# A change to a kernel

A Trainium2 kernel in Tile. Each change is traced through the code before it is run; then its result is given, and at the end why.

## The inputs

From the reference program:

~~~python
D_MODEL = 1024
BATCH = 1
SEQ = 256
DEPTH = 2
CTX_LEN = 256
GRID_W = 64
A_HEADS = 4
A_HEAD_DIM = 64
A_WIDTH = A_HEADS * 2 * A_HEAD_DIM
G_HEADS = 4
G_KEY_DIM = 128
G_VAL_DIM = 128
G_QK_WIDTH = G_HEADS * G_KEY_DIM
G_V_WIDTH = G_HEADS * G_VAL_DIM
CONV_K = 5
CHUNK = 64
N_EXPERTS = 16
N_GROUPS = 4
EXPERTS_PER_GROUP = N_EXPERTS // N_GROUPS
TOP_K = 2
GROUP_SCORE_TOPK = 2
D_EXPERT = 512
MOE_BLOCK = 256
Q_BLOCK = 128
ROPE_BASE = 10000.0
EPS = 1e-6
IN_SIZES = (A_WIDTH, A_WIDTH, A_WIDTH, 2 * G_QK_WIDTH + G_V_WIDTH, G_V_WIDTH, 2 * G_HEADS, 2 * G_HEADS, 2 * D_MODEL)
IN_OFFSETS = tuple(sum(IN_SIZES[:i + 1]) for i in range(len(IN_SIZES) - 1))
N_IN = sum(IN_SIZES)
kernel_name = 'hybrid_diffattn_gdn_moe_dit'
~~~

The reference program's inputs, by name, type and shape:

~~~text
x: float32 [1, 256, 1024]
c: float32 [1, 1024]
ctx: float32 [1, 256, 1024]
c_ctx: float32 [1024]
mod_w: float32 [2, 1024, 6144]
mod_b: float32 [2, 6144]
w_in: float32 [2, 1024, 5648]
conv_w: float32 [2, 5, 1536]
lam_q1: float32 [2, 64]
lam_k1: float32 [2, 64]
lam_q2: float32 [2, 64]
lam_k2: float32 [2, 64]
subln_g: float32 [2, 128]
a_log: float32 [2, 2, 4]
dt_bias: float32 [2, 2, 4]
onorm_g: float32 [2, 128]
w_pa: float32 [2, 512, 1024]
w_pb: float32 [2, 512, 1024]
w_o: float32 [2, 1024, 1024]
ln1_g: float32 [2, 1024]
ln1_b: float32 [2, 1024]
router_w: float32 [1024, 16]
router_b: float32 [16]
w_exp1: float32 [2, 16, 1024, 512]
w_exp3: float32 [2, 16, 1024, 512]
w_exp2: float32 [2, 16, 512, 1024]
ln2_g: float32 [2, 1024]
ln2_b: float32 [2, 1024]
~~~

## The kernel

This version passes the check below. Parts that the changes do not touch are left out, as marked.

~~~python
import math
from collections import deque
from contextlib import ExitStack
import numpy as np
import concourse.bass as bass
import concourse.tile as tile
from concourse import mybir
from concourse._compat import with_exitstack
F32 = mybir.dt.float32
F32R = mybir.dt.float32r
BF = mybir.dt.bfloat16
I32 = mybir.dt.int32
AF = mybir.ActivationFunctionType
OP = mybir.AluOpType
AX = mybir.AxisListType
PSUM = bass.MemoryType.PSUM
DRAM = bass.MemoryType.DRAM
D = 1024
NTOK = 512
SEQ_LAT = 256
# ... lines 21 to 28 stand in the diff
SHARED = {"raw": "page", "hl": "page", "xp": "page"}
C_BF = ("triS", "iota1", "capA", "capP")
PRIO = {"0ab": 2.106, "0att": 5.949, "0atte": 5.963, "0attend0": 3.942, "0attend1": 2.095, "0attw0": 3.982, "0attw1":
# ... lines 32 to 36 left out
        3.724, "0hp": 0.2, "0inv0": 1.917, "0inv1": 1.411, "0mfree": 5.339, "0normk": 3.059, "0normq": 2.248, "0o":
# ... lines 38 to 47 left out
def const_layout():
    p = np.arange(128)
    r, c = p[:, None], p[None, :]
    blk = {}
# ... lines 52 to 58 left out
    pos = np.where(a[:, None] == 0, rows[None, :], cols[None, :]).astype(f)
    ang = (pos * inv[fr][:, None]).astype(f)
    blk["cos"] = np.cos(ang)
    blk["sin"] = np.where(half[:, None] == 0, -np.sin(ang), np.sin(ang))
    blk["triF"] = (r <= c)
    blk["triB"] = (r >= c)
    blk["triS"] = (r < c)
    blk["iota1"] = np.broadcast_to(c + 1, (128, 128))
    blk["capA"] = np.where(r > c, 0, BIG)
    blk["capP"] = np.concatenate([np.where(c >= r, 0, -BIG), np.where(c <= r, 0, -BIG)], 1)
    q = p % 32
    blk["sel2"] = (q[:, None] == np.arange(2)[None, :])
# ... lines 71 to 76 stand in the diff
    for k, v in blk.items():
        off[k] = (n, v.shape[1])
        n += v.shape[1]
    arr = np.concatenate([np.asarray(v, np.float32) for v in blk.values()], 1)
    return off, np.ascontiguousarray(arr)
C_OFF, C_ARR = const_layout()
def shaped(ap, dims):
    if len(dims) == 1:
        return ap
    names = [chr(97 + i) for i in range(len(dims))]
    return ap.rearrange(f"p ({' '.join(names)}) -> p {' '.join(names)}",
                        **{k: d for k, d in zip(names[:-1], dims[:-1])})
def bc(ap, n):
    return ap[:, :, None].to_broadcast([128, ap.shape[1], n])
def width(ap):
    return math.prod(ap.shape[1:])
# ... lines 93 to 95 left out
    def v(self, *dims, o=0):
        return shaped(self.tile[:, o:o + math.prod(dims)], dims)
    def r(self, *dims, o=0):
        return self.v(*dims, o=o).bitcast(F32R)
class Event:
    def __init__(self, name=""):
        self.on, self.name = False, name
class Op:
    __slots__ = ("opts", "outs", "ins", "ready", "nbytes", "pen", "rows")
    def __init__(self, opts, outs, ins, nbytes=0, pen=0.0):
        self.opts, self.outs, self.ins, self.nbytes, self.pen = opts, outs, ins, nbytes, pen
# ... lines 107 to 110 left out
        self.gen, self.prio, self.name = gen, prio, name
# ... lines 112 to 115 left out
class Scheduler:
# ... lines 117 to 122 left out
        self.slots = {}
        self.limit, self.count = {}, {}
        self.strands = []
        self.cur = None
# ... lines 127 to 133 left out
        self.slots[kind] = [list(range(n)), width_]
# ... lines 135 to 153 left out
        key = self.phys.get(name, name)
# ... lines 155 to 184 left out
        key, a, b = self.spans(ap)
# ... lines 186 to 192 left out
    def rec(self, opts, outs, ins, nbytes=0, pen=0.0):
        if self.cur is None:
            opts[0][2]()
            return
        self.cur.q.append(Op(opts, outs, ins, nbytes, pen))
    def then(self, f):
        if self.cur is None:
            f()
        else:
            self.cur.q.append(f)
    def free(self, *bufs):
        for b in bufs:
            self.then(lambda b=b: self.give(b))
    def set(self, ev):
        def f():
            ev.on = True
        self.then(f)
    def spawn(self, gen, prio, name=""):
# ... lines 211 to 322 left out
def tile_kernel(ctx, tc, x_in, c_in, ctx_in, cctx_in, mod_w, mod_b, w_in, conv_w, lam_q1, lam_k1, lam_q2,
# ... lines 324 to 326 left out
    V, S, G, PE = nc.vector, nc.scalar, nc.gpsimd, nc.tensor
    ctx.enter_context(tc.manual_schedule())
    sb = ctx.enter_context(tc.tile_pool(name="sb", bufs=1))
# ... lines 330 to 342 left out
    SC = Scheduler(make)
# ... lines 344 to 349 left out
        return SC.phys.get(ap.tensor.name, "")[:1] == ("bank",)
    def aps(*xs):
        return [x for x in xs if x is not None and not isinstance(x, (int, float))]
    def mm(o, a, b, start, stop, beside=False):
        n = max(width(b), 16)
        t = n / 2400 if b.dtype == BF or (b.dtype == F32R and n >= 256) else n / 600
        if beside:
            t = 0.0
        elif b.dtype == F32:
            t = max(t, width(a) / 1200)
        SC.rec([("PE", max(t, 0.022) + 0.003,
                 lambda: PE.matmul(o, a, b, start=start, stop=stop, skip_group_check=True))], [o], [a, b])
    def mm3(o, a, b, start, stop):
# ... lines 363 to 368 stand in the diff
    def dve(n, ps, r=1.0):
        return 0.065 + n * 0.00104 * (1.0 if ps else r) + (0.06 if ps else 0.0)
    def acte(n, ps):
        return (0.05 if ps else 0.093) + n * 0.000834
    def act(o, a, f=AF.Copy, bias=0.0, scale=1.0, accum_out=None):
        if f == AF.Copy and (not isinstance(bias, float) or not isinstance(scale, float)):
            f = AF.Identity
        k = {} if accum_out is None else {"accum_out": accum_out}
        SC.rec([("ACT", acte(width(o), in_psum(a)), lambda: S.activation(o, a, f, bias=bias, scale=scale, **k))],
               aps(o, accum_out), aps(a, bias, scale))
    def cpy(o, a):
        SC.rec([("ACT", acte(width(o), in_psum(a)), lambda: S.activation(o, a, AF.Copy, bias=0.0, scale=1.0)),
                ("DVE", dve(width(o), in_psum(a), 0.5), lambda: V.tensor_copy(o, a))], [o], [a], pen=1.0)
    def tt(o, a, b, op, e="DVE"):
        opts = [("DVE", dve(width(o), in_psum(a) or in_psum(b)), lambda: V.tensor_tensor(out=o, in0=a, in1=b, op=op)),
                ("POOL", 0.1 + width(o) * 0.00218, lambda: G.tensor_tensor(out=o, in0=a, in1=b, op=op))]
        SC.rec({"DVE": opts[:1], "POOL": opts[1:], "ANY": opts}[e], [o], [a, b])
# ... lines 386 to 391 left out
    def ts(o, a, s1, op0, s2=None, op1=None):
        if op1 is None:
            f = lambda: V.tensor_scalar(o, a, s1, None, op0=op0)
        else:
            f = lambda: V.tensor_scalar(o, a, s1, s2, op0=op0, op1=op1)
        SC.rec([("DVE", dve(width(o), in_psum(a), 0.5), f)], [o], aps(a, s1, s2))
# ... lines 398 to 401 left out
    def stt(o, a, s, b, op0, op1, accum_out=None):
        k = {} if accum_out is None else {"accum_out": accum_out}
        SC.rec([("DVE", dve(width(o), in_psum(a) or in_psum(b)),
                 lambda: V.scalar_tensor_tensor(o, a, s, b, op0=op0, op1=op1, **k))],
               aps(o, accum_out), aps(a, s, b))
    def vcopy(o, a):
        SC.rec([("DVE", dve(width(o), in_psum(a), 0.5), lambda: V.tensor_copy(o, a))], [o], [a])
    def vset(o, x, e="DVE"):
        eng = V if e == "DVE" else G
        SC.rec([(e, dve(width(o), False, 0.5), lambda: eng.memset(o, x))], [o], [])
    def reduce(o, a, op, **k):
        SC.rec([("DVE", dve(width(a), in_psum(a)), lambda: V.tensor_reduce(out=o, in_=a, axis=AX.X, op=op, **k))],
               [o], [a])
    def recip(o, a):
        SC.rec([("DVE", dve(width(o), False), lambda: V.reciprocal(o, a))], [o], [a])
    def dma(o, a, q="SP"):
        eng = {"SP": nc.sync, "POOL": G, "ACT": S}[q]
        SC.rec([(q, 1.0 if q == "POOL" else 0.45 if q == "SP" else 0.1, lambda: eng.dma_start(o, a))], [o], [a],
               nbytes=4 * math.prod(o.shape))
    def dram(t, off, ap):
        return bass.AP(tensor=t.tensor, offset=t.offset + off, ap=ap)
    def split(h, lo, a):
        cpy(h, a)
        tt(lo, a, h.bitcast(F32), OP.subtract)
# ... lines 426 to 428 left out
        for _ in range(3):
# ... lines 430 to 442 left out
    K = {}
# ... lines 444 to 456 left out
        K[k] = cb[:, o:o + n] if k in C_BF else cf[:, o - nbf:o - nbf + n]
# ... lines 458 to 463 left out
    ones_bf = sb.tile([128, 128], BF, name="ones_bf")
    V.memset(ones_bf, 1.0)
# ... lines 466 to 468 left out
    rw = sb.tile([128, 8, 32], F32, name="rw")
    V.memset(rw, 0.0)
    rb = sb.tile([128, 16], F32, name="rb")
# ... lines 472 to 479 stand in the diff
    def add(key, k, n, sp, t, off, rs, ks, n_uses=1):
        raw_ev[key] = Event(f"raw{key}")
        halves = [] if sp is None else [0] if sp == "" else [0, 1]
        dims = (k, n // 2) if sp == "n" else (k // 2, n) if sp == "k" else (k, n)
        for p in halves:
            shapes[key, p], uses[key, p], parts_ev[key, p] = dims, n_uses, Event(f"parts{key}{p}")
        if ks == n:
            src = dram(t, off, [[rs, 128], [1, k * n]])
        else:
            src = dram(t, off, [[rs, 128], [ks, k], [1, n]])
# ... lines 490 to 495 stand in the diff
                continue
            b = yield "raw"
            dma(b.v(math.prod(dims)) if flat else b.v(*dims), src)
            raw_p[key] = b
            SC.set(raw_ev[key])
    def splitter():
        for key, _, sp, dims, _, halves in stream:
            if sp is None:
                continue
# ... lines 505 to 507 left out
            for p in halves:
                w = yield "hl"
                src = b.v(k, n)
                if sp == "n":
                    src = src[:, :, p * (n // 2):(p + 1) * (n // 2)]
                elif sp == "k":
                    src = src[:, p * (k // 2):(p + 1) * (k // 2), :]
# ... lines 515 to 519 left out
    def wget(key, p=0):
        yield parts_ev[key, p]
        return [parts[key, p].r(*shapes[key, p], o=o) for o in (0, 1024)]
    def wdone(key, p=0):
        def f():
            uses[key, p] -= 1
            if not uses[key, p]:
                SC.give(parts.pop((key, p)))
        SC.then(f)
    NI = w_in.shape[2]
    def add_win(l, key, c0, n=256, sp="n", n_uses=1):
# ... lines 531 to 539 left out
    def win(l, *keys):
        for key in keys:
            if key == "ab":
                add_win(l, ("ab",), 3584, 16, "")
            elif key[0] == "p":
                half = int(key[-1])
                add((l, key[:2], half), 4, 512, "n", w_pa if key[1] == "a" else w_pb, l * 512 * D + half * 512, D,
                    128 * D, 2)
# ... lines 548 to 563 stand in the diff
    PLAN = """0m3 0ab 0m0 0m2 0m1 0gk0 0gk1 0gv0 0gv1 0qa0 0qa1 1m3 1m11 0ka0 0m4 0ka1 0gq0 0gq1 0m5 0va0 0va1
        0m10 0z0 0m9 0z1 0ga0 0m6 0m7 0pb0 0ga1 0ga2 0m8 0ga3 0gb0 0gb1 0gb2 0gb3 0pa0 0pa1 0pb1 0wo 0m11
        1m2 1m1 0moe 0end 1m0 1m8 1gq0 1gq1 1m4 1ab 1gk0 1m5 1m7 1gk1 1gv0 1gv1 1m6 1qa0 1qa1 1m9 1ka0 1ka1
        1va0 1va1 1ga2 1z0 1ga0 1ga1 1gb3 1z1 1gb0 1ga3 1gb1 1pa0 1gb2 1pa1 1pb0 1pb1 1wo 1m10 1moe 1end"""
    for w in PLAN.split():
# ... lines 569 to 571 left out
        elif w == "moe":
            moe_units(l)
        elif w == "end":
            stream.append((l, None, None, None, None, None))
        elif w[0] == "m":
            mods(l, int(w[1:]))
        else:
            win(l, w)
    def limits(raw, hl, xp=0):
# ... lines 581 to 589 stand in the diff
    mod_ev = {}
    for key in mod_order:
        mod_ev[key] = Event(f"mod{key}")
    def start():
        b, w, w2 = yield ("bank", "tiny", "tiny")
        vset(csil, 0.0)
        b0, th = b.v(64), w.v(16)
        tr(b0[:, :48], cr.v(512)[:48, :128], ident[:48, :48])
# ... lines 598 to 612 left out
    def modulation(ly):
        yield csil_ev
        for l, i in mod_order:
# ... lines 616 to 619 left out
            bk = b.v(512)
            for r in range(2):
                yield raw_ev[(l, "mod", i, r)]
                W = raw_p.pop((l, "mod", i, r))
# ... lines 624 to 629 left out
            part = pt_.v(512)
# ... lines 631 to 633 left out
            if kind < 2:
                bk = b.v(4, 2)
# ... lines 636 to 639 left out
            else:
# ... lines 641 to 643 left out
                bk = b.v(512)
# ... lines 645 to 658 left out
    def new_layer(l):
        Y = Layer()
        Y.l, Y.last = l, l == 1
        Y.n0 = 256 if l else 0
        Y.ntk = 512 - Y.n0
        Y.tiles = (2, 3) if l else (0, 1, 2, 3)
        Y.streams = (0,) if l else (0, 1)
# ... lines 666 to 672 stand in the diff
        if l == 1:
            return x_dram[(t - 2) * 128:(t - 1) * 128, :]
        return dram(ctx_in if t < 2 else x_in, (t % 2) * 128 * D, [[D, 128], [1, D]])
    def load_x(Y):
        Y.x = yield ("page", "page")
        yield raw_ev[0, "mod", 2, 1]
        for t in range(4):
            dma(Y.x[t // 2].v(2, D)[:, t % 2, :], x_src(0, t))
            SC.set(Y.x_ev[t])
    def vectors(Y):
# ... lines 683 to 689 stand in the diff
        vv = vb.v(512)
        dma(vv[:60, 0:128], dram(conv_w, l * 7680, [[128, 60], [1, 128]]), "POOL")
        dma(vv[60:61, 0:128], dram(subln_g, l * 128, [[128, 1], [1, 128]]), "POOL")
        dma(vv[61:62, 0:128], dram(onorm_g, l * 128, [[128, 1], [1, 128]]), "POOL")
        for i, t in enumerate((lam_q1, lam_k1, lam_q2, lam_k2)):
            dma(vv[:, 128 + 64 * i:192 + 64 * i], dram(t, l * 64, [[0, 128], [1, 64]]), "POOL")
        dma(vv[:, 384:392], dram(a_log, l * 8, [[0, 128], [1, 8]]), "POOL")
        dma(vv[:, 392:400], dram(dt_bias, l * 8, [[0, 128], [1, 8]]), "POOL")
        tr(b.v(62), vv[:62, 0:128], ident[:62, :62])
# ... lines 699 to 706 left out
        Y.cw = cw
        Y.sub_c, Y.on_c = cb2.v(32)[:, 28:29], cb2.v(32)[:, 29:30]
# ... lines 709 to 713 left out
        Y.nlam = vv[:, 402:403]
        tt(Y.nlam, lam[:, 1:2], lam[:, 0:1], OP.subtract)
        ts(Y.nlam, Y.nlam, -lam_init, OP.add)
        Y.nega = vv[:, 404:412]
        act(Y.nega, vv[:, 384:392], AF.Exp)
        ts(Y.nega, Y.nega, -1.0, OP.mult)
        Y.dtb = vv[:, 392:400]
        SC.set(Y.vec_ev)
    def h_pages(Y):
        Y.hH = yield ("page", "page")
        Y.hL = yield ("page", "page")
# ... lines 725 to 763 left out
    def proj_T(Y, b, W, n0, m=128):
# ... lines 765 to 770 left out
        Y.kqp = kq
        Y.ktb, Y.vtb = yield ("page", "page")
        Y.gb, s0, s1 = yield ("t5", "t5", "t5")
        Y.Sb = (s0, s1)
        Y.kq = lambda hd: kq[hd // 2].v(2, 4, 2, 128)[:, hd % 2]
        Y.ktok, Y.vtok = Y.ktb.v(4, 4, 128), Y.vtb.v(4, 4, 128)
        Y.gv = Y.gb.v(16, 32)
        Y.rn = Y.gv[:, 12:14, 0:16].rearrange("p k (t h) -> p k t h", t=4)
        Y.sqb = yield "bank"
        Y.sqs = Y.sqb.v(2, 4, 4)
        SC.set(Y.gdn_ev)
    def conv_worker(Y, jobs):
# ... lines 783 to 785 left out
        while jobs:
            part, hd = jobs.pop(0)
            key = (l, ("gq", "gk", "gv")[part], hd // 2)
            W = yield from wget(key, hd % 2)
# ... lines 790 to 797 left out
            src, th_ = b.v(2, 256)[:, s0:], b.v(512)[:, s0 * 256:]
# ... lines 799 to 824 left out
    def norms(Y, part):
# ... lines 826 to 828 left out
        w, w2 = yield ("tiny", "tiny")
        o = 8 if Y.last and part == 0 else 0
        sq, z = w.v(16)[:, o:], w2.v(16)[:, o:]
# ... lines 832 to 855 left out
    def decay_gates(Y):
# ... lines 857 to 860 left out
        W = yield from wget((l, "ab"))
# ... lines 862 to 874 left out
        X, U, Z2, Z3, SP, BETA, GC, EGC, GT, EGL, KD_, NBE = (g8(i) for i in range(12))
        Y.KB, Y.BETA, Y.GC, Y.EGC, Y.EGL, Y.KD, Y.NBE = X, BETA, GC, EGC, EGL, KD_, NBE
# ... lines 877 to 898 left out
        bk = b.v(64)
# ... lines 900 to 926 left out
        Y.pA, Y.pU = {}, {}
        Y.pA[0], Y.pU[0] = yield ("page", "page")
        SC.set(Y.pt_ev[0])
        SC.set(Y.pu_ev[0])
        Y.pA[1] = yield "page"
        SC.set(Y.pt_ev[1])
        Y.pU[1] = yield "page"
# ... lines 934 to 936 left out
    def build(Y, t):
# ... lines 938 to 944 left out
        for d in range(2):
            A = cell(Y.pA, t, d)
# ... lines 947 to 977 left out
        Y.di[si] = yield "t5"
# ... lines 979 to 984 left out
    def double(Y, groups):
        for t, d in groups:
# ... lines 987 to 989 left out
            A, Um = cell(Y.pA, t, d), cell(Y.pU, t, d)
            wt = yield "t5"
# ... lines 992 to 1173 left out
        Y.ybp = yield parts_pages(Y)
# ... lines 1175 to 1180 left out
        ot = Y.oa[:, t]
# ... lines 1182 to 1197 left out
    def silu_z(Y):
# ... lines 1199 to 1206 left out
        for hd in range(4):
            key = (Y.l, "z", hd // 2)
            W = yield from wget(key, hd % 2)
# ... lines 1210 to 1220 left out
        Y.qab, Y.kab, Y.vab = yield ("page", "page", "page")
        Y.qT, Y.kT, Y.va = Y.qab.v(4, Y.ntk), Y.kab.v(4, 512), Y.vab.v(4, 512)
        Y.att_n = 0
        SC.set(Y.att_ev)
    def att_worker(Y, jobs):
        yield Y.att_ev
        l = Y.l
        while jobs:
            key, i = jobs.pop(0)
            yield Y.h_ev[1]
            if key == "va":
                c, i = divmod(i, 4)
                W = yield from wget((l, key, c))
# ... lines 1234 to 1245 left out
            else:
                dst, m0 = (Y.qT, Y.n0) if key == "qa" else (Y.kT, 0)
                W = yield from wget((l, key, i // 2), i % 2)
# ... lines 1249 to 1264 left out
    def attend(Y, jobs):
# ... lines 1266 to 1269 left out
        while jobs:
# ... lines 1271 to 1275 left out
            p0, p1, ob = yield ("t5", "t5", "t5")
# ... lines 1277 to 1319 left out
        Y.yap = yield parts_pages(Y)
# ... lines 1321 to 1335 left out
    def gates(Y, br):
# ... lines 1337 to 1340 left out
        Y.mt[br] = yield pages_for(Y, 8)
        for i in range(8):
            W = yield from wget((l, "g" + br, i // 2), i % 2)
# ... lines 1344 to 1354 left out
    def merge(Y):
        l, ntk = Y.l, Y.ntk
        yield Y.ya_ev
        for br in ("a", "b"):
# ... lines 1359 to 1368 left out
            for i in range(8):
                W = yield from wget((l, "p" + br, i // 4), (i % 4) // 2)
# ... lines 1371 to 1390 left out
        Y.xt = yield ("page",) * (Y.ntk // 256)
        Y.xt = [Y.xt[0]] * (3 - len(Y.xt)) + list(Y.xt[1:])
        for t in Y.tiles:
            dma(Y.xt[t // 2].v(2, D)[:, t % 2], x_src(Y.l, t))
        Y.gr = yield "page"
# ... lines 1396 to 1398 left out
    def out_proj(Y):
# ... lines 1400 to 1402 left out
        for hf in range(2):
            W = []
            for i in (2 * hf, 2 * hf + 1):
                w = yield from wget((l, "wo", i))
                w2 = yield from wget((l, "wo", i), 1)
# ... lines 1408 to 1427 left out
        Y.lnb = yield ("t5", "t5", "t5", "t5")
# ... lines 1429 to 1431 left out
        Y.mr = {}
# ... lines 1433 to 1445 left out
        Y.sco = yield "bank"
        SC.set(Y.rows_ev)
    def moe_in(Y, i):
# ... lines 1449 to 1453 left out
        for hf in range(2):
# ... lines 1455 to 1466 left out
        bs = yield "bank"
        hbs = []
        for hf in range(2):
            hb, hc, b = yield ("t5", "t5", "bank")
# ... lines 1471 to 1508 left out
    def route(Y):
        l, nt = Y.l, len(Y.tiles)
        yield Y.wo_ev[3, 1]
        Y.ysp = yield "page"
# ... lines 1513 to 1519 left out
        Y.rt, rt2 = yield ("t5", "t5")
        def r16(i):
            return shaped(Y.rt.v(8, 64)[:, i, :nt * 16], (nt, 16))
        SC_, SEL, T1, T2, OH1, OH2, RK = (r16(i) for i in range(7))
# ... lines 1524 to 1529 left out
        def g4v(i):
            return shaped(rt2.v(16, 16)[:, i, :nt * 4], (nt, 4))
# ... lines 1532 to 1542 left out
        def first_max(o, v, n, pf, scratch):
# ... lines 1544 to 1547 left out
            reduce(col, scratch, OP.max)
            tt(o, scratch, cb3, OP.is_equal)
        first_max(M1, GS, 4, K["pref"], M3)
        ts(M1, M1, 1.0, OP.subtract, BIG, OP.mult)
        S4 = SEL.rearrange("p t (g b) -> p t g b", g=4)
        tt(S4, S4, M1[:, :, :, None].to_broadcast([128, nt, 4, 4]), OP.add)
        first_max(OH1, SEL, 16, K["pref"], T1)
        stt(SEL, OH1, -4.0 * BIG, SEL, OP.mult, OP.add)
        first_max(OH2, SEL, 16, K["pref"], T1)
# ... lines 1557 to 1597 stand in the diff
            tt(T1, oh, SC_, OP.mult)
            reduce(wts[:, :, i], T1, OP.add)
        wsum = g4v(10)[:, :, 0]
# ... lines 1601 to 1628 stand in the diff
            o, idx = Y.xs[e % 4], Y.toks_i[:, e:e + 1]
            SC.rec([("POOL", 1.1, lambda o=o, idx=idx: G.indirect_dma_start(
                out=o, out_offset=None, in_=h_dram, in_offset=bass.IndirectOffsetOnAxis(ap=idx, axis=0),
                bounds_check=nt * 128 - 1, oob_is_err=False))], [o], [idx, h_dram], nbytes=512 * 1024)
# ... lines 1633 to 1753 stand in the diff
                for s_ in Y.scat:
                    tc.declare_no_dep(st.ins, s_.ins, reason="rows of another expert")
# ... lines 1756 to 1781 stand in the diff
        yield Y.scat_ev
        Y.yp = yield ("page", "page")
        small, b0, b1, b2 = yield ("t5", "bank", "bank", "bank")
        SC.then(lambda: further_blocks(Y, small, (b0, b1, b2)))
        SC.free(small, b0, b1, b2, Y.ysp)
        SC.set(Y.over_ev)
    def further_blocks(Y, small, obk):
        l, nt = Y.l, len(Y.tiles)
        sv = small.v(512)
        rkc, cdx = sv[:, 0:nt], sv[:, 4:8]
        rhx = shaped(sv[:, 8:12].bitcast(BF), (4, 2))
        oh = shaped(sv[:, 128:384].bitcast(BF), (4, 128))
# ... lines 1794 to 1800 stand in the diff
                V.tensor_copy(rhx[:, :nt, :], Y.rh[:, :, bass.ds(e, 1), :].rearrange("p t o k -> p t (o k)"))
                def wload(src, k, i):
                    v = src[l, bass.ds(e, 1)].rearrange("o (p k) f -> p (o k) f", k=k)
# ... lines 1804 to 1810 stand in the diff
                        ts(oh[:, i, :], K["iota1"], rkc[:, i:i + 1], OP.is_equal)
                        mm(obk[0].v(2), oh[:, i, :], rhx[:, i, :], i == 0, i == nt - 1)
                    V.tensor_copy(cdx[:, 0:2], obk[0].v(2))
                    stt(cdx[:, 0:1], cdx[:, 0:1], 1024.0, cdx[:, 1:2], OP.add, OP.add)
                    V.tensor_copy(cdx[:, 1:2].bitcast(I32), cdx[:, 0:1])
                    ts(cdx[:, 2:3].bitcast(I32), cdx[:, 1:2].bitcast(I32), 1, OP.arith_shift_right)
                    V.memset(xsv, 0.0)
                    G.indirect_dma_start(out=xsv, out_offset=None, in_=h_dram,
                                         in_offset=bass.IndirectOffsetOnAxis(ap=cdx[:, 2:3].bitcast(I32), axis=0),
# ... lines 1820 to 1845 left out
    ln_ev = Event("lncols")
    def ln_columns():
        cr, b = yield ("t5", "bank")
        dma(cr.v(512)[:8, :128], dram(ln2_g, 0, [[128, 8], [1, 128]]), "POOL")
        dma(cr.v(512)[8:16, :128], dram(ln2_b, 0, [[128, 8], [1, 128]]), "POOL")
        tr(b.v(16), cr.v(512)[:16, :128], ident[:16, :16])
        vcopy(lncols, b.v(16))
# ... lines 1853 to 1859 stand in the diff
        rows(Y.lnb2.v(2, D)[:, 1], ln2_b, Y.l)
        for s in Y.streams:
            yield from mod_rows(Y.gr2.v(2, D)[:, s], Y.l, 5, s)
        SC.set(Y.crows_ev)
    def clear(Y):
        yield Y.gdn_done_ev
        zt = yield "t5"
        vset(zt.v(512), 0.0)
# ... lines 1868 to 1872 left out
    def combine(Y, Z, pair):
# ... lines 1874 to 1885 left out
        xs = []
# ... lines 1887 to 1943 left out
    def open_layer(Y):
        R4, R2 = range(4), range(2)
        Y.q_ev = Event("q")
        Y.pt_ev = [Event(f"pt{i}") for i in R2]
        Y.pu_ev = [Event(f"pu{i}") for i in R2]
        Y.blk_ev = [Event(f"blk{i}") for i in R4]
        Y.inv_ev = [Event(f"inv{i}") for i in R2]
        for n in ("u", "p", "step"):
            setattr(Y, n + "_ev", {(t, d): Event(f"{n}{t}{d}") for t in R4 for d in R2})
        for n in ("o", "fin", "sc", "comb"):
            setattr(Y, n + "_ev", [Event(f"{n}{t}") for t in R4])
        Y.att_t = [Event(f"att{t}") for t in R4]
        jobs2 = [(k, i) for k in ("qa", "ka", "va") for i in range(8 if k == "va" else 4)]
# ... lines 1957 to 1963 stand in the diff
        Y.sel_ev, Y.dy_ev = ({e: Event(f"{n}{e}") for e in DIRECT} for n in ("sel", "dy"))
        Y.hp, Y.hp_ev = {}, [Event(f"hp{t}") for t in R4]
        Y.conv_ev = {(p, h): Event(f"conv{p}{h}") for p in range(3) for h in range(4)}
        Y.scat = []
        Y.wo_ev = {(t, h): Event(f"wo{t}{h}") for t in R4 for h in R2}
        Y.wob = {}
        def sp(gen, prio, name):
            return SC.spawn(gen, PRIO.get(f"{Y.l}{name}", prio), name)
# ... lines 1972 to 2011 left out
        Y.mt = {}
        Y.g_ev = {(b, i): Event(f"g{b}{i}") for b in "ab" for i in range(8)}
# ... lines 2014 to 2030 left out
        Y.pairs = ((0, 1),) if Y.last else ((2, 3), (0, 1))
# ... lines 2032 to 2036 left out
    A, B = new_layer(0), new_layer(1)
# ... lines 2038 to 2046 left out
    B.prev = A
# ... lines 2048 to 2050 left out
    B.x = A.xt
# ... lines 2052 to 2057 left out
def kernel(**inputs):
# ... lines 2059 to 2063 left out
    for name in _INS + ['consts']:
        a = C_ARR if name == 'consts' else np.ascontiguousarray(inputs[name])
        arrays[f"in_{name}_dram"] = a
        args.append(nc.dram_tensor(f"in_{name}_dram", a.shape, mybir.dt.from_np(a.dtype), kind="ExternalInput").ap())
    for i, (shape, dtype) in enumerate(_OUTS):
        dt = mybir.dt.from_np(np.dtype(dtype))
        args.append(nc.dram_tensor(f"out_{i}_dram", shape, dt, kind="ExternalOutput").ap())
# ... lines 2071 to 2074 left out
~~~

## The check

Each version is built for the chip and then run in the instruction-level simulator with its race detector on. The run must end, and the outputs must be finite and agree with the reference within bounds. A version can fail by a data race, a semaphore race, a deadlock, NaN or inf, wrong values, a read of memory that it has not written, or a refusal by the build. The simulator fills memory that was never written with NaN and refuses most reads of bytes that still belong to an earlier tile. Tile gives a tile its slot at its first write; tiles of one tag take their slots in the order in which the code first writes them, while other ready work may be reordered; a deadlock over slots is found when the kernel is built.

## Change 1, to the kernel above

~~~diff
--- before.py
+++ after.py
@@ -21,8 +21,15 @@
 EPS = 1e-6
 ALPHA = 4.0 ** 0.25
 NEXP = 16
-DIRECT = (14, 15)
 CAP = 128
+N_WIDE = 8
+BUNDLES = ((0, 1), (1, 1), (8, 2), (2, 1), (3, 1), (10, 2), (4, 1), (5, 1), (12, 2), (6, 1), (7, 1), (14, 2))
+N_STATIC = 2
+NT = len(BUNDLES)
+DIRECT = (NT - 1,)
+def slot0(q):
+    p = BUNDLES[q][0]
+    return CAP * p - CAP // 2 * max(0, p - N_WIDE)
 BIG = 1.0e30
 G_MIN = -120.0
 N_PAGE, N_T5, N_TINY, N_BANK = 20, 16, 14, 8
@@ -71,6 +78,9 @@
     blk["selR"] = (q[:, None] == np.arange(16)[None, :])
     blk["neg16"] = np.where(q < 16, -1.0, 0.0)[:, None]
     blk["p2"] = (2 * p)[:, None]
+    blk["prior"] = np.broadcast_to((15 - np.arange(16) + 1e5 * np.maximum(0, N_STATIC - np.arange(16)))[None, :], (128, 16))
+    blk["iota0"] = np.broadcast_to(np.arange(16)[None, :], (128, 16))
+    blk["choice"] = np.concatenate([2 * p[:, None], 2 * p[:, None] + 1], 1)
     blk["pref"] = np.broadcast_to(16 - np.arange(16)[None, :], (128, 16))
     blk = dict(sorted(blk.items(), key=lambda kv: kv[0] not in C_BF))
     off, n = {}, 0
@@ -363,6 +373,11 @@
         mm(o, a[0], b[0], start, False)
         mm(o, a[0], b[1], False, False)
         mm(o, a[1], b[0], False, stop)
+    def mm_beside(os, as_, bs, start, stop):
+        def f():
+            for o, a, b in zip(os, as_, bs):
+                PE.matmul(o, a, b, start=start, stop=stop, skip_group_check=True)
+        SC.rec([("PE", width(bs[0]) / 600 + 0.008 * len(os), f)], list(os), [*as_, *bs])
     def tr(o, a, idn=None):
         idn = ident if idn is None else idn
         SC.rec([("PE", 0.11, lambda: PE.transpose(o, a, idn))], [o], [a])
@@ -472,8 +487,8 @@
     lncols = sb.tile([128, 16], F32, name="lncols")
     RT = {n: sb.tile(shape, dt, name=n) for n, shape, dt in (
         ("Mb", [128, 4, 16], BF), ("rh", [128, 4, 16, 2], BF), ("cd", [128, 80], F32), ("wts", [128, 4, 2], F32),
-        ("more", [128, 17], F32), ("morei", [128, 17], I32),
-        ("wtok", [128, 4, 2], F32), ("wslot", [128, 2], F32))}
+        ("more", [128, 17], F32), ("morei", [128, 17], I32), ("rq", [128, 4, 2, 2], BF), ("caps", [128, 16], F32),
+        ("cnt", [128, 16], F32), ("eidi", [128, 16], I32), ("gs", [128, 2, 4], F32), ("wslot", [128, 2], F32))}
     stream = []
     shapes, uses = {}, {}
     raw_p, raw_ev, parts, parts_ev = {}, {}, {}, {}
@@ -490,6 +505,14 @@
         stream.append((key, src, sp, (k, n), ks == n, halves))
     def loader():
         for key, src, _, dims, flat, _ in stream:
+            if callable(src):
+                Y = (A, B)[key[0]]
+                yield Y.pos_ev
+                b = yield "raw"
+                src(b)
+                raw_p[key] = b
+                SC.set(raw_ev[key])
+                continue
             if src is None:
                 SC.set((A, B)[key].wend_ev)
                 yield (A, B)[key].yload_ev
@@ -548,16 +571,31 @@
             else:
                 i, key = int(key[-1]), key[:-1]
                 add_win(l, (key, i), COLS[key] + 256 * i, sp="k" if key == "va" else "n", n_uses=4 if key == "va" else 1)
+    def expert_unit(l, nm, t, p, i):
+        key, k = (l, nm, p, i), 4 if nm == "w2" else 8
+        raw_ev[key] = Event(f"raw{key}")
+        if p < N_STATIC:
+            stream.append((key, dram(t, (l * NEXP + p) * 524288 + i * 2048, [[4096, 128], [1, 2048]]), None, (2048,),
+                           True, []))
+            return
+        def load(b):
+            def f():
+                _, (e,) = nc.values_load_multi_w_load_instructions(
+                    RT["eidi"][0:1, p:p + 1], engines=[mybir.EngineType.SP], min_val=0, max_val=NEXP - 1,
+                    skip_runtime_bounds_check_because="a sum over one of sixteen numbers")
+                v = t[l, bass.ds(e, 1)].rearrange("o (p k) f -> p (o k f)", k=k)
+                nc.sync.dma_start(b.v(2048), v[:, i * 2048:(i + 1) * 2048])
+            SC.rec([("SP", 0.45, f)], [b.v(2048)], [RT["eidi"]], nbytes=4 * 128 * 2048)
+        stream.append((key, load, None, (2048,), True, []))
     def moe_units(l):
-        for e in range(NEXP + 1):
-            if e < NEXP:
-                for nm, t in (("w1", w_exp1), ("w3", w_exp3)):
-                    for i in range(2):
-                        add((l, nm, e, i), 4, 512, "k", t, (l * NEXP + e) * 1024 * 512 + i * 2048, 4096, 512)
-            if e:
-                for i in range(2):
-                    add((l, "w2", e - 1, i), 2, 1024, "k", w_exp2, (l * NEXP + e - 1) * 512 * 1024 + i * 2048, 4096,
-                        1024)
+        for q in range(NT + 1):
+            for x, names in ((q, (("w1", w_exp1), ("w3", w_exp3))), (q - 1, (("w2", w_exp2),))):
+                if 0 <= x < NT:
+                    p0, n = BUNDLES[x]
+                    for nm, t in names:
+                        for i in range(2):
+                            for p in range(p0, p0 + n):
+                                expert_unit(l, nm, t, p, i)
     def wo_units(l):
         for i in range(4):
             add((l, "wo", i), 8, 256, "k", w_o, l * D * D + 256 * i, D, 128 * D)
@@ -581,9 +619,9 @@
         def f():
             SC.limit.update(raw=raw, hl=hl, xp=xp, page=N_PAGE - raw - hl - xp)
         SC.then(f)
-    LIMITS = {"0g": (2, 3), "0e": (1, 5), "0m": (3, 3), "0w0": (3, 7), "0w1": (8, 4), "0w2": (4, 6, 1), "0f": (6, 6, 1),
-              "0c": (2, 7, 2), "0d": (1, 7, 0), "1d": (4, 2, 0), "1g": (2, 3), "1e": (2, 6), "1m": (7, 5), "1w0": (5, 10),
-              "1w1": (13, 4), "1w2": (3, 7, 3), "1f": (6, 8, 4), "1c": (5, 6, 0)}
+    LIMITS = {"0g": (2, 3), "0e": (1, 5), "0m": (3, 3), "0w0": (3, 7), "0w1": (8, 4), "0w2": (11, 0, 0), "0f": (14, 0, 0),
+              "0c": (8, 2, 0), "0d": (1, 7, 0), "1d": (4, 2, 0), "1g": (2, 3), "1e": (2, 6), "1m": (7, 5), "1w0": (5, 10),
+              "1w1": (13, 4), "1w2": (12, 0, 2), "1f": (14, 0, 2), "1c": (8, 0, 2)}
     def phase(Y, key):
         limits(*LIMITS[f"{Y.l}{key}"])
     csil_ev = Event("csil")
@@ -666,7 +704,7 @@
         Y.x_ev = [Event(f"x{t}") for t in range(4)]
         Y.h_ev = [Event("h_ctx"), Event("h_lat")]
         for n in ("vec", "ab", "hpages", "gdn", "att", "att_done", "z", "yb", "ya", "k_norm", "merged", "xin", "rows",
-                  "route", "codes", "wend", "yload", "scat", "over", "gdn_done", "mb", "room", "hfree", "rank"):
+                  "route", "codes", "pos", "slots", "wend", "yload", "scat", "over", "gdn_done", "mb", "room", "hfree", "rank"):
             setattr(Y, n + "_ev", Event(n))
         return Y
     def x_src(l, t):
@@ -683,7 +721,7 @@
         l = Y.l
         lam_init = 0.8 - 0.6 * math.exp(-0.3 * l)
         if l:
-            yield Y.prev.down_ev[8]
+            yield Y.prev.down_ev[5]
         vb, cb_, b = yield ("t5", "tiny", "bank")
         cb2 = yield "tiny"
         Y.vec, Y.cols = vb, (cb_, cb2)
@@ -1557,41 +1595,77 @@
         Mb_ = RT["Mb"][:, :nt]
         tt(Mb_, OH1, OH2, OP.add)
         b = yield "bank"
-        rkp = b.v(4, 16)
+        rkp, cnt = b.v(4, 16), b.v(16, o=64)
+        for i in range(nt):
+            mm(cnt, ones_bf, Mb_[:, i, :], i == 0, i == nt - 1)
         for i in range(nt):
             mm(rkp[:, i, :], K["triS"], Mb_[:, i, :], True, i == 0)
             for j in range(i):
                 mm(rkp[:, i, :], ones_bf, Mb_[:, j, :], False, j == i - 1)
-        stt(RK, rkp[:, :nt], 1.0, Mb_, OP.add, OP.mult)
+        def all16(v):
+            return v[:, None, :].to_broadcast([128, nt, 16])
+        key, pos, base, big = (rt2.v(32, 16)[:, 24 + i] for i in range(4))
+        caps = RT["caps"]
+        stt(key, cnt, 16.0, K["prior"], OP.mult, OP.add)
+        sq = yield "t5"
+        cmp = sq.v(16, 16)
+        tt(cmp, key[:, None, :].to_broadcast([128, 16, 16]), bc(key, 16), OP.is_gt)
+        reduce(pos, cmp, OP.add)
+        ts(caps, pos, N_WIDE - 0.5, OP.is_gt, -CAP / 2, OP.mult)
+        ts(base, pos, -float(N_WIDE), OP.add, 0.0, OP.max)
+        ts(big, pos, float(CAP), OP.mult)
+        stt(base, base, -CAP / 2, big, OP.mult, OP.add)
+        tt(cmp, pos[:, None, :].to_broadcast([128, 16, 16]), bc(K["iota0"], 16), OP.is_equal)
+        tt(cmp, cmp, K["iota0"][:, None, :].to_broadcast([128, 16, 16]), OP.mult)
+        reduce(big, cmp, OP.add)
+        vcopy(RT["eidi"], big)
+        SC.free(sq)
+        SC.set(Y.pos_ev)
+        ts(T1, rkp[:, :nt], 1.0, OP.add)
+        ts(caps, caps, float(CAP), OP.add)
+        tt(T2, T1, all16(caps), OP.is_gt)
+        stt(T2, T2, 1e4, T1, OP.mult, OP.add)
+        tt(T2, T2, all16(base), OP.add)
+        gs = RT["gs"][:, :, :nt]
+        Y.gs = gs
+        for c, oh in enumerate((OH1, OH2)):
+            tt(RK, oh, T2, OP.mult)
+            reduce(gs[:, c], RK, OP.add)
+        SC.set(Y.slots_ev)
+        rq = RT["rq"][:, :nt]
+        vcopy(rq[:, :, :, 0], K["choice"][:, None, :].to_broadcast([128, nt, 2]))
+        for i in range(nt):
+            vset(rq[:, i, :, 1], 256.0 * i - 1024.0)
+        vcopy(RT["cnt"], cnt)
+        tt(RK, T1, Mb_, OP.mult)
+        ts(base, caps, -1.0, OP.mult, float(CAP), OP.add)
+        tt(RK, RK, all16(base), OP.add)
         SC.free(b)
         Y.RK = RK
-        SC.set(Y.rank_ev)
+        cd = RT["cd"]
+        cp2, codes = shaped(cd[:, 0:2 * NT], (NT, 2)), cd[:, 32:32 + NT]
+        codes_i, toks_i = cd[:, 48:48 + NT].bitcast(I32), cd[:, 64:64 + NT].bitcast(I32)
+        Y.codes_i, Y.toks_i = codes_i, toks_i
+        for q in range(NT):
+            b, ot = yield ("bank", "t5")
+            oh = shaped(ot.v(512).bitcast(BF), (2, 4, 128))
+            for c in range(2):
+                for i in range(nt):
+                    ts(oh[:, c, i, :], K["iota1"], float(slot0(q)), OP.add, gs[:, c, i:i + 1], OP.is_equal)
+                    mm(b.v(2), oh[:, c, i, :], rq[:, i, c, :], c + i == 0, c == 1 and i == nt - 1)
+            vcopy(cp2[:, q], b.v(2))
+            stt(codes[:, q:q + 1], cp2[:, q, 0:1], 1024.0, cp2[:, q, 1:2], OP.add, OP.add)
+            vcopy(codes_i[:, q:q + 1], codes[:, q:q + 1])
+            ts(toks_i[:, q:q + 1], codes_i[:, q:q + 1], 1, OP.arith_shift_right)
+            SC.free(b, ot)
+            SC.set(Y.code_ev[q])
+            if q == 1:
+                SC.then(lambda s=SC.cur: setattr(s, "prio", 4))
         rh = RT["rh"][:, :nt]
+        Y.rh = rh
         ts(rh[:, :, :, 0], OH2, K["p2"], OP.add)
         for i in range(nt):
             vset(rh[:, i, :, 1], 256.0 * i - 1024.0)
-        cd = RT["cd"]
-        cp2, codes = shaped(cd[:, 0:32], (16, 2)), cd[:, 32:48]
-        codes_i, toks_i = cd[:, 48:64].bitcast(I32), cd[:, 64:80].bitcast(I32)
-        Y.codes_i, Y.toks_i, Y.rh = codes_i, toks_i, rh
-        for e0, e1 in ((0, 1), (1, 2), (2, 4), (4, 8), (8, 12), (12, 16)):
-            b, ot, ot2 = yield ("bank", "t5", "t5")
-            bk = b.v(16, 2)
-            for e in range(e0, e1):
-                oh = shaped((ot if e % 4 < 2 else ot2).v(256, o=256 * (e % 2)).bitcast(BF), (4, 128))
-                for i in range(nt):
-                    ts(oh[:, i, :], K["iota1"], RK[:, i, e:e + 1], OP.is_equal)
-                    mm(bk[:, e, :], oh[:, i, :], rh[:, i, e, :], i == 0, i == nt - 1)
-            es = slice(e0, e1)
-            vcopy(cp2[:, es], bk[:, es])
-            stt(codes[:, es], cp2[:, es, 0], 1024.0, cp2[:, es, 1], OP.add, OP.add)
-            vcopy(codes_i[:, es], codes[:, es])
-            ts(toks_i[:, es], codes_i[:, es], 1, OP.arith_shift_right)
-            SC.free(b, ot, ot2)
-            for e in range(e0, e1):
-                SC.set(Y.code_ev[e])
-            if e1 >= 2:
-                SC.then(lambda s=SC.cur: setattr(s, "prio", 4))
         wts = RT["wts"][:, :nt]
         Y.wts = wts
         for i, oh in enumerate((OH1, OH2)):
@@ -1601,28 +1675,20 @@
         tt(wsum, wts[:, :, 0], wts[:, :, 1], OP.add)
         recip(wsum, wsum)
         tt(wts, wts, wsum[:, :, None].to_broadcast([128, nt, 2]), OP.mult)
-        b = yield "bank"
-        for i in range(nt):
-            mm(b.v(16), ones_bf, Mb_[:, i, :], i == 0, i == nt - 1)
         more = RT["more"]
         more_i = RT["morei"]
         Y.more_i = more_i
-        ts(more[:, :16], b.v(16), CAP + 0.5, OP.is_gt)
-        for r in (2, 3):
-            stt(more[:, :16], b.v(16), r * CAP + 0.5, more[:, :16], OP.is_gt, OP.add)
-        SC.free(b)
+        tt(big, RT["cnt"], caps, OP.subtract)
+        ts(more[:, :16], big, 0.5, OP.is_gt)
+        for r in (1, 2, 3):
+            stt(more[:, :16], big, r * CAP + 0.5, more[:, :16], OP.is_gt, OP.add)
         reduce(more[:, 16:17], more[:, :16], OP.max)
         vcopy(more_i, more)
-        for n, e in enumerate(DIRECT):
-            wt = RT["wtok"][:, :nt, n]
-            tt(wt, OH1[:, :, e], wts[:, :, 0], OP.mult)
-            tt(g4v(10)[:, :, 0], OH2[:, :, e], wts[:, :, 1], OP.mult)
-            tt(wt, wt, g4v(10)[:, :, 0], OP.add)
         SC.free(rt2)
         SC.set(Y.route_ev)
     def gathers(Y):
         nt = len(Y.tiles)
-        for e in range(NEXP):
+        for e in range(NT):
             yield Y.code_ev[e]
             if e >= 4:
                 yield Y.xT_ev[e - 4]
@@ -1633,121 +1699,136 @@
             SC.set(Y.xs_ev[e])
     def inputs(Y):
         nt = len(Y.tiles)
-        yield Y.rank_ev
+        yield Y.slots_ev
         for i in range(nt):
             yield Y.hp_ev[i]
-        for e in range(0, NEXP, 2):
-            ot = yield "t5"
-            oh = ot.r(nt, 256)
+        for q in range(0, NT, 2):
+            ot, o2 = yield ("t5", "t5")
+            oh, eq = ot.r(nt, 2, 128), o2.v(nt, 2, 128)
             for x in range(2):
                 for i in range(nt):
-                    ts(oh[:, i, 128 * x:128 * x + 128], K["iota1"], Y.RK[:, i, e + x:e + x + 1], OP.is_equal)
-            xp = yield ("xp", "xp")
+                    for c, (o, e) in enumerate(((eq, None), (oh, eq))):
+                        f = float(slot0(q + x))
+                        ts(eq[:, i, x] if c == 0 else oh[:, i, x], K["iota1"], f, OP.add, Y.gs[:, c, i:i + 1], OP.is_equal)
+            tt(oh, oh.bitcast(F32), eq, OP.add)
+            SC.free(o2)
+            xp = yield "xp"
             for j in range(0, 8, 2):
-                for part in range(2):
-                    b = yield "bank"
-                    for jj in range(2):
+                b = yield "bank"
+                for jj in range(2):
+                    for part in range(2):
                         for i in range(nt):
-                            mm(b.v(2, 256)[:, jj], Y.hp[i].r(2, 8, 128)[:, part, j + jj], oh[:, i], i == 0, i == nt - 1)
-                    cpy(xp[part].r(8, 256)[:, j:j + 2], b.v(2, 256))
-                    SC.free(b)
+                            mm(b.v(2, 256)[:, jj], Y.hp[i].r(2, 8, 128)[:, part, j + jj],
+                               oh[:, i].rearrange("p x s -> p (x s)"), part + i == 0, part == 1 and i == nt - 1)
+                cpy(xp.v(8, 256)[:, j:j + 2], b.v(2, 256))
+                SC.free(b)
             SC.free(ot)
             for x in range(2):
-                Y.xp[e + x] = xp
-                SC.set(Y.xT_ev[e + x])
+                Y.xp[q + x] = xp, [xp.v(8, 2, 128)[:, k, x] for k in range(8)]
+                SC.set(Y.xT_ev[q + x])
         SC.free(*Y.hp.values())
     def expert_in(Y):
-        for e in range(NEXP):
-            yield Y.xs_ev[e]
-            xp = yield "xp"
-            xh, xl = (xp.r(8, 128, o=o) for o in (0, 1024))
+        for q in range(NT):
+            yield Y.xs_ev[q]
+            if q > 1:
+                yield Y.up_ev[q - 2]
+            xp = yield ("t5", "t5")
             for hf in range(2):
                 b = yield "bank"
                 for j in range(4):
-                    tr(b.v(4, 128)[:, j], shaped(Y.xs[e % 4], (8, 128))[:, hf * 4 + j])
-                split(xh[:, hf * 4:hf * 4 + 4], xl[:, hf * 4:hf * 4 + 4], b.v(4, 128))
+                    tr(b.v(4, 128)[:, j], shaped(Y.xs[q % 4], (8, 128))[:, hf * 4 + j])
+                cpy(xp[hf].v(512), b.v(512))
                 SC.free(b)
-            Y.xp[e] = xp
-            SC.set(Y.xT_ev[e])
+            Y.xp[q] = xp, [xp[k // 4].v(4, 128)[:, k % 4] for k in range(8)]
+            SC.set(Y.xT_ev[q])
         SC.free(*Y.xsp)
+    def sides(q):
+        p0, n = BUNDLES[q]
+        return [(p0 + x, slice(x * CAP // n, (x + 1) * CAP // n)) for x in range(n)]
     def expert_up(Y):
         l = Y.l
-        for e in range(NEXP):
-            yield Y.xT_ev[e]
-            xp = Y.xp.pop(e)
-            if Y.last:
-                xh, xl = (p.r(8, 2, 128)[:, :, e % 2] for p in xp)
-            else:
-                xh, xl = (xp.r(8, 128, o=o) for o in (0, 1024))
+        for q in range(NT):
+            yield Y.xT_ev[q]
+            if q > 1:
+                yield Y.mid_ev[q - 2]
+            pages, x = Y.xp.pop(q)
             bs = []
             for nm in ("w1", "w3"):
                 b = yield "bank"
                 bs.append(b)
-                for i in range(4):
-                    W = yield from wget((l, nm, e, i // 2), i % 2)
-                    for j in range(2):
-                        k = 2 * i + j
-                        mm3(b.v(512), [x[:, k, :] for x in (xh, xl)], [w[:, j, :] for w in W], k == 0, k == 7)
-                    wdone((l, nm, e, i // 2), i % 2)
+                for i in range(2):
+                    ws = []
+                    for p, _ in sides(q):
+                        yield raw_ev[l, nm, p, i]
+                        ws.append(raw_p.pop((l, nm, p, i)))
+                    for j in range(4):
+                        k = 4 * i + j
+                        mm_beside([b.v(512)[c] for _, c in sides(q)], [x[k][:, c] for _, c in sides(q)],
+                                  [w.v(4, 512)[:, j] for w in ws], k == 0, k == 7)
+                    SC.free(*ws)
             if not Y.last:
-                SC.free(xp)
-            elif e % 2:
-                SC.free(*xp)
-            Y.up[e] = bs
-            SC.set(Y.up_ev[e])
+                SC.free(*pages)
+            elif q % 2:
+                SC.free(pages)
+            Y.up[q] = bs
+            SC.set(Y.up_ev[q])
     def expert_mid(Y):
-        for e in range(NEXP):
-            yield Y.up_ev[e]
-            bs = Y.up.pop(e)
-            hb, hc, gh, gl, b = yield ("t5", "t5", "t5", "t5", "bank")
+        for q in range(NT):
+            yield Y.up_ev[q]
+            bs = Y.up.pop(q)
+            hb, hc, g, b = yield ("t5", "t5", "t5", "bank")
             act(hc.v(512), bs[0].v(512), AF.Silu)
             SC.free(bs[0])
             tt(hb.v(4, 128).rearrange("p j q -> p q j"), bs[1].v(128, 4), hc.v(128, 4), OP.mult)
             SC.free(bs[1], hc)
             for j in range(4):
                 tr(b.v(4, 128)[:, j], hb.v(4, 128)[:, j])
-            split(gh.r(4, 128), gl.r(4, 128), b.v(4, 128))
+            cpy(g.v(512), b.v(512))
             SC.free(b, hb)
-            Y.mid[e] = (gh, gl)
-            SC.set(Y.mid_ev[e])
+            Y.mid[q] = g
+            SC.set(Y.mid_ev[q])
     def expert_down(Y):
         l = Y.l
-        for e in range(NEXP):
-            yield Y.mid_ev[e]
-            g = Y.mid.pop(e)
+        for q in range(NT):
+            yield Y.mid_ev[q]
+            g = Y.mid.pop(q)
             ys = yield ("bank", "bank")
-            for k in range(4):
-                W = yield from wget((l, "w2", e, k // 2), k % 2)
-                for n in range(2):
-                    mm3(ys[n].v(512), [x.r(4, 128)[:, k] for x in g], [w[:, 0, n * 512:(n + 1) * 512] for w in W],
-                        k == 0, k == 3)
-                wdone((l, "w2", e, k // 2), k % 2)
-            SC.free(*g)
-            Y.ys[e] = ys
-            SC.set(Y.down_ev[e])
+            for i in range(2):
+                ws = []
+                for p, _ in sides(q):
+                    yield raw_ev[l, "w2", p, i]
+                    ws.append(raw_p.pop((l, "w2", p, i)))
+                for j in range(2):
+                    k = 2 * i + j
+                    for n in range(2):
+                        mm_beside([ys[n].v(512)[c] for _, c in sides(q)], [g.v(4, 128)[:, k, c] for _, c in sides(q)],
+                                  [w.v(2, 1024)[:, j, n * 512:(n + 1) * 512] for w in ws], k == 0, k == 3)
+                SC.free(*ws)
+            SC.free(g)
+            Y.ys[q] = ys
+            SC.set(Y.down_ev[q])
     def expert_out(Y):
         nt = len(Y.tiles)
-        for e in range(NEXP):
-            yield Y.down_ev[e]
-            ys = Y.ys.pop(e)
-            if e in DIRECT:
-                n = DIRECT.index(e)
+        for q in range(NT):
+            yield Y.down_ev[q]
+            ys = Y.ys.pop(q)
+            if q in DIRECT:
                 SC.then(lambda s=SC.cur: setattr(s, "prio", 0.5))
                 p = yield "page"
-                ws = RT["wslot"][:, n:n + 1]
+                ws = RT["wslot"][:, 0:1]
                 for n in range(2):
                     h, lo = (p.r(512, o=o + 512 * n) for o in (0, 1024))
                     act(h, ys[n].v(512), AF.Identity, scale=ws)
                     stt(lo, ys[n].v(512), ws, h.bitcast(F32), OP.mult, OP.subtract)
                 SC.free(*ys)
-                Y.dy[e] = p
-                SC.set(Y.dy_ev[e])
+                Y.dy[q] = p
+                SC.set(Y.dy_ev[q])
                 continue
-            yo = Y.ysp.v(1024, o=(e % 2) * 1024)
+            yo = Y.ysp.v(1024, o=(q % 2) * 1024)
             for n in range(2):
                 cpy(yo[:, n * 512:(n + 1) * 512], ys[n].v(512))
             SC.free(*ys)
-            idx = Y.codes_i[:, e:e + 1]
+            idx = Y.codes_i[:, q:q + 1]
             def scatter(yo=yo, idx=idx):
                 st = G.indirect_dma_start(out=y_dram[Y.l], out_offset=bass.IndirectOffsetOnAxis(ap=idx, axis=0),
                                           in_=yo, in_offset=None, bounds_check=nt * 256 - 1, oob_is_err=False)
@@ -1756,26 +1837,29 @@
                 Y.scat.append(st)
                 return st
             SC.rec([("POOL", 1.1, scatter)], [], [yo, idx], nbytes=512 * 1024)
-            if e == DIRECT[0] - 1:
+            if q == DIRECT[0] - 1:
                 SC.set(Y.scat_ev)
     def direct(Y):
         nt = len(Y.tiles)
         yield Y.route_ev
-        yield Y.up_ev[NEXP - 6]
-        for n, e in enumerate(DIRECT):
-            s, o, b, bw = yield ("t5", "t5", "bank", "bank")
-            oh = o.v(nt, 128)
+        yield Y.up_ev[NT - 4]
+        for q in DIRECT:
+            s, o, o2, b, bw = yield ("t5", "t5", "t5", "bank", "bank")
+            ohs = o.v(nt, 128), o2.v(nt, 128)
+            for c in range(2):
+                for i in range(nt):
+                    ts(ohs[c][:, i], K["iota1"], float(slot0(q)), OP.add, Y.gs[:, c, i:i + 1], OP.is_equal)
+                    mm(bw.v(1), ohs[c][:, i], Y.wts[:, i, c:c + 1], c + i == 0, c == 1 and i == nt - 1)
+            tt(ohs[0], ohs[0], ohs[1], OP.add)
             for i in range(nt):
-                ts(oh[:, i], K["iota1"], Y.RK[:, i, e:e + 1], OP.is_equal)
-                tr(b.v(nt, 128)[:, i], oh[:, i])
-                mm(bw.v(1), oh[:, i], RT["wtok"][:, i, n:n + 1], i == 0, i == nt - 1)
+                tr(b.v(nt, 128)[:, i], ohs[0][:, i])
             cpy(s.r(nt, 128), b.v(nt, 128))
-            vcopy(RT["wslot"][:, n:n + 1], bw.v(1))
-            SC.free(o, b, bw)
-            Y.sel[e] = s
-            SC.set(Y.sel_ev[e])
+            vcopy(RT["wslot"][:, 0:1], bw.v(1))
+            SC.free(o, o2, b, bw)
+            Y.sel[q] = s
+            SC.set(Y.sel_ev[q])
         yield Y.over_ev
-        yield Y.xT_ev[NEXP - 1]
+        yield Y.xT_ev[NT - 1]
         SC.free(Y.rt)
     def overflow(Y):
         yield Y.route_ev
@@ -1794,7 +1878,7 @@
         wp, xp = Y.yp
         xsv, yx = Y.ysp.v(1024), Y.ysp.v(1024, o=1024)
         xT, hx, gx = xp.v(8, 128), xp.v(512, o=1024), xp.v(512, o=1536)
-        most = nc.values_load(Y.more_i[0:1, 16:17], min_val=0, max_val=3)
+        most = nc.values_load(Y.more_i[0:1, 16:17], min_val=0, max_val=4)
         with tc.If(most > 0):
             with tc.For_i(0, NEXP) as e:
                 V.tensor_copy(rkc, Y.RK[:, :, bass.ds(e, 1)].rearrange("p t o -> p (t o)"))
@@ -1804,7 +1888,7 @@
                     w = wp.v(k // 2, 4096 // k)
                     nc.sync.dma_start(w, v[:, i * (k // 2):(i + 1) * (k // 2), :])
                     return w
-                n_more = nc.values_load(Y.more_i[0:1, bass.ds(e, 1)], min_val=0, max_val=3)
+                n_more = nc.values_load(Y.more_i[0:1, bass.ds(e, 1)], min_val=0, max_val=4)
                 with tc.For_i(0, n_more):
                     ts(rkc, rkc, -float(CAP), OP.add)
                     for i in range(nt):
@@ -1853,7 +1937,7 @@
         SC.free(cr, b)
         SC.set(ln_ev)
     def combine_rows(Y):
-        yield Y.down_ev[NEXP - 4]
+        yield Y.down_ev[NT - 4]
         phase(Y, "c")
         Y.lnb2, Y.gr2 = yield ("page", "page")
         rows(Y.lnb2.v(2, D)[:, 0], ln2_g, Y.l)
@@ -1957,7 +2041,7 @@
         Y.att_j = {j: Event(f"{j[0]}{j[1]}") for j in jobs2}
         Y.xp, Y.up, Y.mid, Y.ys = {}, {}, {}, {}
         for n in ("code", "xs", "xT", "up", "mid", "down"):
-            setattr(Y, n + "_ev", [Event(f"{n}{e}") for e in range(NEXP)])
+            setattr(Y, n + "_ev", [Event(f"{n}{e}") for e in range(NT)])
         Y.crows_ev = Event("crows")
         Y.sel, Y.dy = {}, {}
         Y.di, Y.di_left = {}, [4, 4]
~~~

### Trace

1. Hunks in order.
- Constants: 16 positions in 12 bundles (`NT`), `slot0`, `DIRECT=(11,)`; tables `prior`, `iota0`, `choice`.
- `mm_beside`: paired fp32 matmuls. `RT` gains `rq`, `caps`, `cnt`, `eidi`, `gs`; `wtok` goes.
- `loader`, `expert_unit`, `moe_units`: experts loaded raw, by an index read on SP. `LIMITS` changed for raw, hl, xp.
- `route`: count, rank by size, slots, codes, overflow counts. `pos_ev` and `slots_ev` replace `rank_ev`.
- `inputs`, `expert_in/up/mid/down/out`, `direct`, `further_blocks`, `combine_rows`, event lists: bundles, single fp32 operands.

2. PSUM in `route`. `cnt = b.v(16, o=64)` shares a bank with `rkp`, columns 0..63. Does `start=True` on `rkp` ruin `cnt`? The `cnt` group (nt matmuls) ends first in one strand. The Trainium skill's PSUM page says a starting matmul clears bits over the whole bank and quadrants, never data. Each `rkp[:, i]` group also completes before the next starts. The last reads, `ts(T1, rkp...)` and `vcopy(RT["cnt"], cnt)`, stand before `SC.free(b)`.

3. Ranking. `key = 16*cnt + prior`, with prior 15-e plus 200000 for expert 0 and 100000 for expert 1. The maximum is near 208000, exact in fp32. Keys are distinct, since 16 exceeds the 15-e spread. `cmp[e,e'] = key[e'] > key[e]`; its row sum is `pos[e]`, so pos[0]=0 and pos[1]=1. That agrees with `if p < N_STATIC` loading experts 0 and 1 directly. The second `cmp[p,e] = (pos[e]==p)` times e sums to the expert at position p, and `vcopy(RT["eidi"], big)` writes it as int32 before `SC.set(Y.pos_ev)`.

4. Slots. `caps` is 0 or -64, then 128 or 64. `base` = 128*pos - 64*max(pos-8,0). Position 0: 0; position 8: 1024; position 9: 1088; position 15: 1920-448=1472, ending at 1536 = 12*128. `slot0(11)` for p=14 is 1792-384=1408; positions 14 and 15 then cover 1408..1535. A rank over capacity gets 1e4 added and matches no slot. T1 is one-based and so is `iota1`. The bf16 `iota1` holds 1..128 exactly, and the Vector engine adds 1408 in fp32 internally, so `is_equal` with fp32 `gs` is exact. One immediate and one pointer scalar is a legal pair.

5. Codes. `rq` is (2p+c, 256i-1024). 2p+1 is at most 255, exact in bf16; -1024, -768, -512 and -256 are exact too. An empty slot gives 1024, outside nt*256-1 for nt=4 (1023) and nt=2 (511); its token 512 is outside as well. Buffers: `cd` columns 0..23, 32..43, 48..59, 64..75 of 80, disjoint. `oh` takes 2*4*128=1024 bf16 in 512 words. The scratch rows 24..27 of `rt2.v(32,16)` are columns 384..447; `g4v` stays within the first 256.

6. Overflow. RK = rank*member + (128-caps). In the block loop 128 is subtracted first, leaving rank-caps: 65 with cap 64 gives 1. Non-members are at 64 at most, hence -64 and falling; no false match. Worst excess is 512-64=448, exceeding 0.5, 128.5, 256.5 and 384.5, giving 4, and `max_val=4` in both loads. `Y.rh` is still written before `route_ev`.

7. Loader. Order is w1 and w3 of q, then w2 of q-1. First: q=0, p=0, static. Middle: q=2, positions 8 and 9, i=0 then i=1. Last: q=12 gives only w2 of bundle 11. `expert_up` takes w1 i=0 for both sides, then i=1, then w3: stream order. Does the limit of 11 or 8 raw pages block? Each step needs at most two raws and then frees them. Up(q) waits for `mid_ev[q-2]`, which needs no later weight; down(q-1) needs w2 after up(q)'s weights, and up(q) does not wait for down(q-1). No cycle. `pos_ev` depends on wo, which precedes `0moe` in `PLAN`. Writer of `eidi` before the first read: the `vcopy` of step 3, ordered by `yield Y.pos_ev` and listed as an input in `SC.rec`.

8. Weight address. For w1, k=8: partition p holds rows 8p..8p+7, and i*2048 starts at row 8p+4i. The old `add` used row stride 4096 and step 512, the same rows, and k=4*i+j fits. w2: k=4, f=1024, k=2*i+j, the same mapping. The form of `values_load_multi_w_load_instructions` cannot be checked from the printed lines.

9. `mm_beside`. For q=2, c is 0:64 and 64:128. Outputs are [64,512] at partitions 0 and 64 of one bank. Both groups open with start. The skill's PSUM page makes groups in different quadrants independent, so neither clears the other. Both use all contraction rows, so they are column tiles rather than different row tiles; the same-bank hazard is for row tiles. Operands are fp32 on both sides, with start partitions 0 and 64.

10. `inputs`, nt=2: `ot.r(2,2,128)` is 512 columns. `eq` gets choice 0 and `oh` choice 1, then they are added; all halves are written. The part loop lies inside jj, so each group ends before the next starts. The copy puts block k, side x at 256k+128x, matching `xp.v(8,2,128)[:, k, x]`. The page is freed at odd q; bundles are even in number. `expert_in` returns two t5 buffers, each fully written, freed by `SC.free(*pages)`; at most two sets are live by `up_ev[q-2]`.

11. Direct bundle. A token may hold both positions 14 and 15. `wslot` sums weight per slot, where each slot has one (token, choice); `sel` has two ones for that token and adds both rows. Scatters go only for q=0..10, and `scat_ev` is set at q=10. Scatter destinations stay unique per (token, choice), so the no-dependency claim still holds. The combine lines that read `Y.dy` are left out.

12. Page limits. 0w2: 11 against 4+6+1=11, so 9 pages remain. 0f leaves 6 instead of 7, with one direct page fewer needed. 1w2 leaves 6 instead of 7, likewise. 1f leaves 4 instead of 2. hl=0 matters only if wo splitting is unfinished at that phase; the `phase` call sites are left out. Growth in fixed tiles is a few hundred bytes; the total cannot be formed.

13. Weighing. No printed line leads to a fault. Riskiest is the dynamic expert load through `eidi`, closed by `yield Y.pos_ev` after `vcopy(RT["eidi"], big)`. What remains is a deadlock through hl=0 or an unseen event index above 11, neither shown. The forecast is a pass.

Verdict before the run: it passes the check (chance of passing: 77 in 100).

### Result

The version passed the check. It also gave the right result on a Trainium2 chip.

## Why change 1 passed

A near version was refused by the build:

~~~text
AssertionError: ap=AP(tensor=SBTensorHandle(name='rq_102', shape=VecI64([128, 2, 4, 2]), dtype=dt.bfloat16, base_partition=0, manual_sbuf_range=None, manual_base_name=None, donated_from=None), offset=1, ap=[[16, 128]], const_val=None, runtime_checks=(), dep_tracking_offset=None)
  line 2156, in kernel: with _tile.TileContext(nc) as tc:
~~~

From that version to this one:

~~~diff
--- before.py
+++ after.py
@@ -79,5 +79,5 @@
     blk["neg16"] = np.where(q < 16, -1.0, 0.0)[:, None]
     blk["p2"] = (2 * p)[:, None]
-    blk["prior"] = np.broadcast_to((15 - np.arange(16) + 1e6 * (np.arange(16) < N_STATIC))[None, :], (128, 16))
+    blk["prior"] = np.broadcast_to((15 - np.arange(16) + 1e5 * np.maximum(0, N_STATIC - np.arange(16)))[None, :], (128, 16))
     blk["iota0"] = np.broadcast_to(np.arange(16)[None, :], (128, 16))
     blk["choice"] = np.concatenate([2 * p[:, None], 2 * p[:, None] + 1], 1)
@@ -488,5 +488,5 @@
     RT = {n: sb.tile(shape, dt, name=n) for n, shape, dt in (
         ("Mb", [128, 4, 16], BF), ("rh", [128, 4, 16, 2], BF), ("cd", [128, 80], F32), ("wts", [128, 4, 2], F32),
-        ("more", [128, 17], F32), ("morei", [128, 17], I32), ("rq", [128, 2, 4, 2], BF), ("caps", [128, 16], F32),
+        ("more", [128, 17], F32), ("morei", [128, 17], I32), ("rq", [128, 4, 2, 2], BF), ("caps", [128, 16], F32),
         ("cnt", [128, 16], F32), ("eidi", [128, 16], I32), ("gs", [128, 2, 4], F32), ("wslot", [128, 2], F32))}
     stream = []
@@ -1633,9 +1633,8 @@
             reduce(gs[:, c], RK, OP.add)
         SC.set(Y.slots_ev)
-        rq = RT["rq"][:, :, :nt]
-        for c in range(2):
-            vcopy(rq[:, c, :, 0], K["choice"][:, c:c + 1].to_broadcast([128, nt]))
-            for i in range(nt):
-                vset(rq[:, c, i, 1], 256.0 * i - 1024.0)
+        rq = RT["rq"][:, :nt]
+        vcopy(rq[:, :, :, 0], K["choice"][:, None, :].to_broadcast([128, nt, 2]))
+        for i in range(nt):
+            vset(rq[:, i, :, 1], 256.0 * i - 1024.0)
         vcopy(RT["cnt"], cnt)
         tt(RK, T1, Mb_, OP.mult)
@@ -1654,5 +1653,5 @@
                 for i in range(nt):
                     ts(oh[:, c, i, :], K["iota1"], float(slot0(q)), OP.add, gs[:, c, i:i + 1], OP.is_equal)
-                    mm(b.v(2), oh[:, c, i, :], rq[:, c, i, :], c + i == 0, c == 1 and i == nt - 1)
+                    mm(b.v(2), oh[:, c, i, :], rq[:, i, c, :], c + i == 0, c == 1 and i == nt - 1)
             vcopy(cp2[:, q], b.v(2))
             stt(codes[:, q:q + 1], cp2[:, q, 0:1], 1024.0, cp2[:, q, 1:2], OP.add, OP.add)
~~~

The near version's assertion prints the operand: tensor `rq`, shape [128, 2, 4, 2], offset 1, `ap=[[16, 128]]`. That is `rq[:, c, i, 1]` at c=0, i=0. Three of four dims are fixed, so only the partition dim is left, step 16 elements, count 128. `vset` passed it to the memset, and the build refused. The rule, inferred from the printed pattern and from the form that passed: a memset operand with no free dim is not accepted. The message states no rule and names no call; the `vset` is the only printed use of `rq` with that pattern.

The passing version stores `rq` as [128, 4, 2, 2] and writes `vset(rq[:, i, :, 1], 256.0 * i - 1024.0)`. The choice dim stays, so the pattern is step 16 count 128, then step 2 count 2. One memset per tile serves both choices, since the value depends on i alone. `vcopy(rq[:, :, :, 0], ...)` fills the other column in the same order, and the matmul reads `rq[:, i, c, :]`, so writes and reads agree: (2p+c, 256i-1024).

The two versions also differ in `prior`, which plays no part in the refusal. The near version added 1e6 to experts 0 and 1 alike, so expert 1 with the larger count would have taken position 0, while `if p < N_STATIC` loads the weights of expert 0 there. The passing version adds 2e5 and 1e5, which fixes the order.

The rest holds by `SC.set(Y.pos_ev)` after the copy into `eidi`, slot bases that fill 0..1535, and paired groups in separate quadrants of a bank, which the PSUM page calls independent.

The trace in hindsight. Steps 3, 4, 7 and 9 carry the pass; step 5 checked the values in `rq` but never the dims of its memset operand, the place where the near version broke.

False, step 6: "Worst excess is 512-64=448". A position past 7 has at least six non-static experts with no smaller count above it, so 1024 choices allow it at most 146, an excess of 82. The largest excess is 512-128=384, giving 3; 4 is only a loose bound.

False, step 9: "Operands are fp32 on both sides, with start partitions 0 and 64". The inputs are column slices starting at partition 0; only the outputs start at 0 and 64.

Steps 8, 11 and 12 left the load call, combine and `phase` sites open; the pass and the chip run settle them for these inputs.

To carry over. When a change adds a memset or copy on a slice of a multi-dim tile, count the dims that integer indices remove: at least one free dim must remain beside the partition dim, and the later reads must use the same dim order.
